# A change to a kernel

A Trainium2 kernel in raw Bass. Each change is traced through the code before it is run; then its result is given, and at the end why.

## The inputs

From the reference program:

~~~python
D_MODEL = 1024
BATCH = 1
SEQ = 256
DEPTH = 2
GRID_W = 64
CTX_LEN = 256
N_MIXERS = 3
N_POOL_LAYERS = len(range(0, DEPTH, N_MIXERS))
N_DIFF_LAYERS = len(range(1, DEPTH, N_MIXERS))
N_NAT_LAYERS = len(range(2, DEPTH, N_MIXERS))
D_FF = ((8 * D_MODEL // 3 + 255) // 256) * 256
N_MOD = 9
POOL_WINDOWS = (2, 4, 8, 16)
POOL_GROUPS = len(POOL_WINDOWS)
POOL_GW = D_MODEL // POOL_GROUPS
DIFF_HEADS = 8
DIFF_HD = D_MODEL // DIFF_HEADS // 2
NAT_HEADS = 16
NAT_HD = D_MODEL // NAT_HEADS
NAT_WIN_ROWS = 8
NAT_WIN_COLS = 16
ROPE_THETA = 10000.0
Q_BLOCK = 128
NORM_EPS = 1e-6
HEAD_DIM = 64
N_A_LAYERS = DEPTH // 2
N_B_LAYERS = DEPTH - N_A_LAYERS
MEM_LEN = 256
MEM_HEADS = 4
MEM_W = MEM_HEADS * HEAD_DIM
RWKV_HEADS = (D_MODEL - MEM_W) // HEAD_DIM
RWKV_W = RWKV_HEADS * HEAD_DIM
DECAY_LORA = 64
AAA_LORA = 64
GATE_LORA = 128
RWKV_SHIFT_W = 3 * RWKV_W + DECAY_LORA + AAA_LORA + GATE_LORA
A_IN_W = RWKV_SHIFT_W + MEM_W
DIL_GROUP_HEADS = 4
BLOCK = 128
def setup_inputs(seed=0):
    out = dict(first_inputs(seed))
    for name, value in second_inputs(seed + 1).items():
        if name != "x":
            out[name + "_2"] = value
    return out
def setup_inputs(seed=0):
    import zlib
    import numpy as np
    out = dict(_drawn_inputs(seed))
    spreads = {}
    factors = {'ffn_pre_norm_2': 4.526,
     'mix_norm_2': 3.098,
     'ffn_post_norm_2': 5.571,
     'mem_norm_2': 8.0,
     'mem_q_norm_2': 8.0,
     'mem_k_norm_2': 8.0,
     'a_w_up_2': 4.593,
     'a_a0_2': 3.288,
     'a_kk_scale_2': 51.008,
     'a_k_a_2': 5.88,
     'a_lnx_g_2': 26.386,
     'a_lnx_b_2': 53.551,
     'b_q_norm_2': 8.0,
     'kv_norm_2': 8.0,
     'kv_k_norm_2': 8.0,
     'rel_bias_2': 12.093}
    for name, (base, spread) in spreads.items():
        noise = np.random.default_rng([zlib.crc32(name.encode()), seed]).standard_normal(out[name].shape)
        drawn = base * np.exp(spread * noise) if base else spread * noise
        out[name] = __import__('jax').numpy.asarray(drawn.astype(out[name].dtype))
    for name, factor in factors.items():
        out[name] = (out[name] * factor).astype(out[name].dtype)
    return out
~~~

## The kernel

This version passes the check below. Parts that the changes do not touch are left out, as marked.

~~~python
import math
from contextlib import ExitStack
import numpy as np
import concourse.bass as bass
from concourse import mybir
D = 1024
KT = D // 128
NX = 256
NTOK = 512
DFF = 2816
GROUPS = DFF // 256
CHUNK = 2048
# ... lines 13 to 27 left out
def vector_columns():
# ... lines 29 to 34 left out
    at, col = {}, 0
# ... lines 36 to 40 left out
def constants():
    p = np.arange(128)
    half = p // 64
# ... lines 44 to 88 left out
    at, col, cols = {}, 0, []
# ... lines 90 to 94 left out
def pool_matrices():
    t, m = np.arange(NX), np.zeros((4, NX, NX), np.float32)
    for g, w in enumerate(POOL_WINDOWS):
        lo, hi = np.clip(t - w // 2, 0, NX - 1), np.clip(t - w // 2 + w - 1, 0, NX - 1)
# ... lines 99 to 123 left out
ADA_PLAN = ((6, 4), (8, 3), (2, 4))
# ... lines 125 to 130 left out
LATE = (5, 7)
def ada_slots(f):
    ahead, per = ADA_PLAN[f]
    return [per + q % (ADA_SLOTS - per) for q in range(ahead)], per
def ada_fills(f, slot):
    ahead, per = ada_slots(f)
# ... lines 137 to 142 left out
FIRST = {}
TILE0 = []
DONE = []
for _kind, _i, _tiles in STREAM:
    FIRST[_kind, _i] = len(DONE)
# ... lines 148 to 158 left out
def pack(a):
    def cols(w, width=256):
# ... lines 161 to 175 left out
    for kind, i, _ in STREAM:
# ... lines 177 to 191 left out
        elif kind == "qkv":
            qkv = cols(a["diff_w_qkv"][0])
# ... lines 194 to 202 left out
    for name, col in at.items():
# ... lines 204 to 218 left out
def build(nc, W, ADA, CB, XT, MEMT, VEC, CST, PM, BT, REL, LAM, W0B, LORA, GUP, OUT, stop=None):
    f32, f32r = mybir.dt.float32, mybir.dt.float32r
    ACT, ALU, AX = mybir.ActivationFunctionType, mybir.AluOpType, mybir.AxisListType
    add, sub, mult, amax = ALU.add, ALU.subtract, ALU.mult, ALU.max
# ... lines 223 to 230 left out
    with ExitStack() as ctx:
        def sb(name, shape, dt=f32):
            return ctx.enter_context(nc.sbuf_tensor(name, shape, dt))
        def sem(name):
            return ctx.enter_context(nc.semaphore(name))
# ... lines 236 to 239 left out
        tsq = sb("tsq", [128, KT * NTOK])
        with nc.sbuf_tensor("hh", [128, KT, NTOK], f32r) as hh, nc.sbuf_tensor("hl", [128, KT, NTOK], f32r) as hl:
            pass
        with nc.sbuf_tensor("off_h", [128, SHIFT], f32), nc.sbuf_tensor("hh2", [128, KT, NTOK], f32r) as hh2, nc.sbuf_tensor("hl2", [128, KT, NTOK], f32r) as hl2:
            pass
        big = sb("big", [128, 2 * KT * NTOK + 64])
        with nc.sbuf_tensor("ah", [128, 2, NTOK], f32r) as ah, nc.sbuf_tensor("al", [128, 2, NTOK], f32r) as al:
            pass
        with nc.sbuf_tensor("off_a", [128, SHIFT], f32), nc.sbuf_tensor("ah2", [128, 2, NTOK], f32r) as ah2, nc.sbuf_tensor("al2", [128, 2, NTOK], f32r) as al2:
            pass
        hid = sb("hid", [128, 4 * NTOK + 64])
        wide, narrow = (hh, hl, ah, al), (hh2, hl2, ah2, al2)
# ... lines 252 to 259 left out
        rstd = sb("rstd", [128, NTOK])
        lamb = sb("lamb", [128, 256])
        cols = sb("cols", [128, 64])
        stay = sb("stay", [128, 20])
        ps_g = ctx.enter_context(nc.psum_tensor("ps_g", [128, 2, 512], f32))
        ps_u = ctx.enter_context(nc.psum_tensor("ps_u", [128, 2, 512], f32))
# ... lines 266 to 269 left out
        def C(name, n=128):
            return cst[:, cat[name]:cat[name] + n]
        ident, ones, blk = C("ident"), C("ones"), C("blk")
        BANK = [ps_g[:, 0, :], ps_g[:, 1, :], ps_u[:, 0, :], ps_u[:, 1, :]]
        HALVES = (slice(0, NX), slice(NX, NTOK))
        MEM_HALF = (HALVES[1], HALVES[0])
        w_here = [sem(f"w_here{s}") for s in range(SLOTS)]
        w_hi, w_lo = sem("w_hi"), sem("w_lo")
        mm_done = sem("mm_done")
        o_free = sem("o_free")
        c_in, c_late, x_in, m_in, pm_in, bt_in, rel_in, lora_in, lam_in = (sem(s) for s in (
            "c_in", "c_late", "x_in", "m_in", "pm_in", "bt_in", "rel_in", "lora_in", "lam_in"))
        nm_sq, nm_sum, nm_std, nm_rstd = sem("nm_sq"), sem("nm_sum"), sem("nm_std"), sem("nm_rstd")
# ... lines 283 to 288 stand in the diff
        act_seq, dve_seq = sem("act_seq"), sem("dve_seq")
        y_hi, y_ready = sem("y_hi"), sem("y_ready")
        pl_mm, pl_copied = sem("pl_mm"), sem("pl_copied")
        lam_sum, lam_exp = sem("lam_sum"), sem("lam_exp")
        me_sq, me_sum, me_std, me_inv, me_t, me_hi, me_ready = (sem(n) for n in (
            "me_sq", "me_sum", "me_std", "me_inv", "me_t", "me_hi", "me_ready"))
        ro_mm, ro_sin, ro_done = sem("ro_mm"), sem("ro_sin"), sem("ro_done")
        sl_sq, sl_sum, sl_std, sl_inv, sl_back, sl_y = (sem(n) for n in ("sl_sq", "sl_sum", "sl_std", "sl_inv", "sl_back", "sl_y"))
        hn_sq, hn_sum, hn_std, hn_inv, hn_back, hn_done = (sem(n) for n in ("hn_sq", "hn_sum", "hn_std", "hn_inv", "hn_back", "hn_done"))
        at_s, at_m, at_e, at_p = sem("at_s"), sem("at_m"), sem("at_e"), sem("at_p")
        at_b = [sem(f"at_b{i}") for i in range(4)]
        at_t, at_c, at_o, at_y = sem("at_t"), sem("at_c"), sem("at_o"), sem("at_y")
        bi_row, bi_sb, bi_dram = sem("bi_row"), sem("bi_sb"), sem("bi_dram")
        rw = {n: sem("rw_" + n) for n in (
            "move", "shift", "lora", "z", "zb", "zs", "a_mm", "a_act", "a_free", "g_mm", "g_act", "sq", "ss", "std", "inv", "back", "kk", "bsq", "bsum", "bout", "bon",
            "cum", "dec", "feat", "tp", "tm", "lp", "lmask", "p", "pm", "t", "ti", "tt", "tit", "mv", "mvx", "tx", "txs", "rp", "rps",
            "lpm", "mp", "mpm", "tib", "gz", "gzs", "s", "ss2", "y", "y_in", "yout", "mean", "cen", "var", "vstd", "vinv", "vback", "fin")}
        q_sq = sem("q_sq")
        out_done = sem("out_done")
# ... lines 308 to 321 left out
        ROWS = [slice(row, row + 4) for row in ADA_ROWS]
# ... lines 323 to 374 left out
        bias = [cut(scr, at, 768, "p (g n) -> p g n", g=3) for at in (8192, 8960, 0, 768)]
# ... lines 376 to 417 left out
        def att_diff(g0):
            units = []
# ... lines 420 to 427 left out
        def att_mem(l):
            units = []
            for h in range(4):
                k, r = HEADS(h)
                for tt in range(2):
                    t = slice(tt * 128, (tt + 1) * 128)
                    units.append(dict(
                        scores=[((slice(0, 128), 0, slice(0, 256)), mem_q[l][r, k, t], mem_k[r, k, :])], width=256, subs=1, nb=2,
                        rows=r, v=[mem_v[:, b, h * 64:(h + 1) * 64] for b in range(2)],
                        y=y_all[r, (6 if l == 0 else 2) + k, t], bias=None))
            return units
        def att_dil():
            units = []
# ... lines 441 to 460 left out
        def qkv_bank(i):
            T = QKV_T0 + i
            return ps_o[:, T % BANKS if i < 4 else 2 + T % 2, :]
# ... lines 464 to 497 left out
        def _(pool):
# ... lines 499 to 504 left out
            def ada_load(b, slot, i=None, per=0):
                at = (b - ADA_B0) * 128
                rows = ADA[at:at + 128, :] if i is None else ADA[ds(i * (per * 128) + at, 128), :]
                pool.dma_start(ada_w[:, slot, :], rows).then_inc(ad_here[slot], 16)
            def ada_loads(f):
                (b0, _), (n, per) = ADA_RANGE[f], ADA_PLAN[f]
                ahead, _ = ada_ahead(f)
                ring = ADA_SLOTS - per
                for b, slot, _ in ahead[:ring]:
                    ada_load(b, slot)
                for s in range(per):
                    ada_load(b0 + n + s, s)
                for b, slot, _ in ahead[ring:]:
                    pool.wait_ge(ad_done, b - ring - ADA_B0 + 1)
                    ada_load(b, slot)
                with pool.Fori(0, GROUPS - 2) as i:
                    for s in range(per):
                        pool.wait_ge(ad_done, i * per + (b0 + n + s - ADA_B0 + 1))
                        ada_load(b0 + n + per + s, s, i, per)
                pool.wait_ge(ad_done, ADA_RANGE[f][1] - ADA_B0)
            ada_loads(0)
            pool.dma_start(pool_m.rearrange("p g b n -> p (g b n)"), PM).then_inc(pm_in, 16)
            ada_loads(1)
            ada_loads(2)
            pool.dma_start(cst[:, cat["cos"]:ncst], CST[:, cat["cos"]:ncst]).then_inc(c_late, 16)
            pool.wait_ge(mm_done, DONE[FIRST["qkv", 0]])
            pool.dma_start(mem_x, MEMT).then_inc(m_in, 16)
            pool.wait_ge(o_free, freed(TILE0[FIRST["ffn", 3]]))
            pool.dma_start(lora, LORA).then_inc(lora_in, 16)
            pool.dma_start(gup, GUP).then_inc(lora_in, 16)
            pool.wait_ge(mm_done, DONE[FIRST["a_in", 0] - 1])
            pool.dma_start(w0b, W0B).then_inc(lora_in, 16)
            pool.wait_ge(o_free, freed(TILE0[FIRST["ffn", 5]]))
            pool.dma_start(mem_x, MEMT).then_inc(m_in, 16)
            pool.dma_start(bt, BT).then_inc(bt_in, 16)
            pool.wait_ge(bi_sb, 3)
            pool.dma_start(bass.AP(bias_rows, 0, [[512, 4], [2048, 3], [1, 512]]), rowb.rearrange("p (g n) -> p g n", g=3)).then_inc(bi_dram, 16)
            pool.wait_ge(bi_dram, 16)
            for u, unit in enumerate(ATT[3]):
                j, tt = unit["bias"]
                if u >= NB:
                    pool.wait_ge(at_m, DIL0 + u - NB + 1)
                pool.dma_start(bias[u % NB], bass.AP(bias_rows, j * 512 + tt * 128, [[1, 128], [2048, 3], [1, 256]])).then_inc(at_b[u % NB], 16)
# ... lines 548 to 550 left out
        def _(act):
            hh, hl, ah, al = wide
            st = {"seq": 0, "k": 0, "t": 0, "h": 0, "hn": 0, "y": 0, "late": []}
            def link(ins):
                st["seq"] += 1
                ins.then_inc(act_seq, 1)
                act.wait_ge(act_seq, st["seq"])
            def split_hi(n, i=None, step=1, per=SLOTS):
                if n >= PADDED:
                    return
                off = 0 if i is None else i
                act.wait_ge(w_here[n % SLOTS], off * (16 * per // SLOTS) + 16 * (n // SLOTS + 1))
                if n >= SLOTS:
                    act.wait_ge(mm_done, off * step + DONE[n - SLOTS])
                nc.scalar.activation(whi[:, n % SLOTS, :], wraw[:, n % SLOTS, :], ACT.Copy).then_inc(w_hi, 1)
            def square(src, N, ready, d):
                ready(act, d)
                nc.scalar.activation(tsq[:, d * NTOK:d * NTOK + N], src(d)[:, 0:N], ACT.Square).then_inc(nm_sq, 1)
            def norm(src, N, B, mode, ready, n, part=None, squared=False, again=False, memory=None, early=False, then=None, o=0, rows=range(KT)):
                k = st["k"]
                st["k"] += not again
                if st["h"]:
                    act.wait_ge(h_ready, st["h"])
                if not again:
                    nc.scalar.activation(cols[:, 61:62], C("eps", 1), ACT.Sqrt)
                    for d in range(0 if not squared else KT, KT):
                        square(src, N, ready, d)
                    if memory is not None or early:
                        split_hi(st["late"].pop())
# ... lines 580 to 607 stand in the diff
                    split_hi(st["late"].pop())
            def late_norm(f, g, ready, read, o):
                k = st["k"]
                st["k"] += 1
                act.wait_ge(h_ready, st["h"])
                nc.scalar.activation(cols[:, 61:62], C("eps", 1), ACT.Sqrt)
                act.wait_ge(mm_done, DONE[read])
                for d in range(KT):
                    ready(act, d)
                    nc.scalar.activation(hh[:, d, o:o + NX], x[:, d, 0:NX], ACT.Identity, scale=g(d)).then_inc(nm_hi, 1)
                    nc.scalar.activation(tsq[:, d * NTOK:d * NTOK + NX], x[:, d, 0:NX], ACT.Square).then_inc(nm_sq, 1)
                st["h"] += KT
                while st["late"]:
                    split_hi(st["late"].pop())
                act.wait_ge(nm_sum, k + 1)
                nc.scalar.activation(rstd[:, 0:NX], late_bank(f), ACT.Sqrt, bias=C("eps", 1), scale=1.0 / D).then_inc(nm_std, 1)
# ... lines 624 to 629 left out
            def memory_std(l):
                act.wait_ge(me_sum, l + 1)
                nc.scalar.activation(rstd[:, NX:NTOK], ps_u[:, 0, 0:NX], ACT.Sqrt, bias=C("eps", 1), scale=1.0 / D).then_inc(me_std, 1)
            def memory_hi(l):
                if l:
                    act.wait_ge(mm_done, DONE[FIRST["ffn", 6] - 1])
                for d in range(KT):
                    act.wait_ge(me_t, l * KT + d + 1)
                    nc.scalar.activation(hh[:, d, MEM_HALF[l]], mem_t[d], ACT.Copy).then_inc(me_hi, 1)
            def memory_out(l, q):
                n = FIRST["memkv", l]
                act.wait_ge(mm_done, DONE[n - 1] + q + 1)
                src = ps_o[:, (TILE0[n] + q) % BANKS, 0:NX]
                dst = mem_k[:, q, :] if q < 2 else mem_v[:, q - 2, :]
                nc.scalar.activation(dst, src, ACT.Copy).then_inc(o_free, 1)
            def ffn(f, N, then=None):
# ... lines 646 to 648 left out
                def silu(done, group, scaled):
# ... lines 650 to 653 left out
                    else:
                        act.wait_ge(mm_done, done)
                    src = gate_scaled if f in LATE else ps_g[:, :, 0:N]
                    nc.scalar.activation(sg[:, :, 0:N], src, ACT.Silu).then_inc(g_act, 1)
                def hidden(group):
                    act.wait_ge(u_mul, group + 1)
                    nc.scalar.activation(ah[:, :, 0:N], tmp[:, :, 0:N], ACT.Copy).then_inc(a_hi, 1)
                per, step, _, _, n_down, n_last = ffn_pass(f)
                if f == 0:
                    act.wait_ge(cb_in, 16)
                    nc.scalar.activation(ada_c, ada_c, ACT.Silu).then_inc(ad_c, 1)
# ... lines 665 to 671 left out
                with act.Fori(0, GROUPS - 1) as i:
# ... lines 673 to 678 left out
                    act.wait_ge(mm_done, i * step + DONE[n_down])
# ... lines 680 to 689 left out
            def head_norm():
                st["hn"] += 1
                act.wait_ge(hn_sum, st["hn"])
                nc.scalar.activation(head_rows, BANK[3][0:16, 0:NX], ACT.Sqrt, bias=C("eps", 1)[0:16], scale=1.0 / 64).then_inc(hn_std, 1)
            def split_y(src, nt, width=NX):
                nc.scalar.activation(hh[:, 0:nt, 0:width], src, ACT.Copy).then_inc(y_hi, 1)
            def attention(a):
                U = ATT[a]
# ... lines 698 to 707 left out
                def exp(u):
                    g, unit = AT0[a] + u, U[u]
# ... lines 710 to 712 left out
                    bank = att_scores(g)
# ... lines 714 to 720 left out
            def subln_root(part):
                act.wait_ge(sl_sum, part + 1)
                nc.scalar.activation(subln_rows[part], subln_sums[part][32:40, 0:NX], ACT.Sqrt, bias=C("eps", 1)[32:40], scale=1.0 / 128).then_inc(sl_std, 1)
            def subln_hi(b):
                act.wait_ge(sl_y, b + 1)
                nc.scalar.activation(hh[:, 2 * b:2 * b + 2, 0:NX], y_all[:, 2 * b:2 * b + 2, :], ACT.Copy).then_inc(y_hi, 1)
            def recurrent_in():
                exp, copy = attention(1)
                n0 = FIRST["a_in", 0]
                for t, i in enumerate(A_IN):
                    act.wait_ge(mm_done, DONE[n0 - 1] + t + 1)
                    if i >= 20:
                        nc.scalar.activation(mem_q[0][:, t, :], in_bank(t), ACT.Copy).then_inc(o_free, 1)
                    else:
# ... lines 735 to 738 left out
                        nc.scalar.activation(proj[:, i, 1:257], in_bank(t), ACT.Identity, scale=stay[:, i:i + 1]).then_inc(o_free, 1)
# ... lines 740 to 743 left out
                    if t == 9:
                        act.wait_ge(rw["ss"], 1)
                        nc.scalar.activation(head_rows, BANK[2][0:16, 0:NX], ACT.Sqrt).then_inc(rw["std"], 1)
# ... lines 747 to 750 left out
                    if t == 11:
                        act.wait_ge(rw["a_mm"], 1)
                        for j in range(RT):
                            nc.scalar.activation(aa[:, j, :], third(A_BANKS, j), ACT.Sigmoid, bias=V("a_a0_2", j)).then_inc(rw["a_act"], 1)
# ... lines 755 to 765 left out
                    if t == 16:
                        act.wait_ge(rw["g_mm"], 1)
                        for j in range(RT):
                            nc.scalar.activation(gg[j], third(G_BANKS, j), ACT.Copy).then_inc(rw["g_act"], 1)
                    if t == 18:
                        act.wait_ge(rw["bsum"], 1)
                        for b in range(3):
                            nc.scalar.activation(kk_sq[:, 2 * b:2 * b + 2, :], G_BANKS[b].rearrange("p (i n) -> p i n", n=NX), ACT.Copy).then_inc(rw["bout"], 1)
            def dilated_in():
# ... lines 775 to 781 left out
                def root(out):
                    st["hn"] += 1
                    act.wait_ge(hn_sum, st["hn"])
                    nc.scalar.activation(head_rows, BANK[2][0:16, 0:NX], ACT.Sqrt, bias=C("eps", 1)[0:16], scale=1.0 / 64).then_inc(hn_std, 1)
                for t, i in enumerate(B_Q):
                    act.wait_ge(mm_done, DONE[n - 1] + t + 1)
                    nc.scalar.activation(q_g[:, i, :] if i < 6 else mem_q[1][:, i - 6, :], q_bank(t), ACT.Copy).then_inc(o_free, 1)
# ... lines 789 to 799 left out
            def dilated_out():
                exp, copy = attention(3)
                for u in range(8):
# ... lines 803 to 805 left out
                    if u == 3:
                        act.wait_ge(at_y, AT0[3])
                        nc.scalar.activation(hh[:, 2:4, 0:NX], y_all[:, 2:4, :], ACT.Copy).then_inc(y_hi, 1)
                    if u == 6:
                        act.wait_ge(at_y, AT0[3] + 4)
                        nc.scalar.activation(hh[:, 0, 0:NX], y_all[:, 0, :], ACT.Copy).then_inc(y_hi, 1)
                copy(7)
                act.wait_ge(at_y, AT0[4])
                nc.scalar.activation(hh[:, 1, 0:NX], y_all[:, 1, :], ACT.Copy).then_inc(y_hi, 1)
# ... lines 815 to 844 left out
            nc.scalar.activation(sc[:], V("c", 0, 16), ACT.Silu).then_inc(ad_silu, 1)
            act.wait_ge(ad_silu, 1)
            nc.scalar.activation(cs[:, :, 0:2], sc[:].rearrange("p (v k) -> p k v", v=2), ACT.Copy).then_inc(ad_hi, 1)
# ... lines 848 to 855 left out
            def pool_copy(u):
                act.wait_ge(pl_mm, u + 1)
                if u >= 4:
                    act.wait_ge(mm_done, DONE[FIRST["pool", 0] - 1] + 2 * ((u - 4) // 2) + 2)
                nc.scalar.activation(pool_z[u % 4], pool_bank(u), ACT.Copy).then_inc(pl_copied, 1)
# ... lines 861 to 873 left out
            nc.scalar.activation(cols[:, 58:60], cols[:, 56:58], ACT.Exp).then_inc(lam_exp, 1)
            diff_attention()
            chunks("wo", 0, late=1)
            hh, hl, ah, al = narrow
# ... lines 878 to 883 left out
            norm(lambda d: x[:, d, :], NX, None, "split", lambda eng, d: eng.wait_ge(nm_t, t_final), FIRST["ffn", 4])
# ... lines 885 to 890 left out
            def decays(i):
# ... lines 892 to 897 left out
                nc.scalar.activation(dinv.rearrange("p (u n) -> p u n", u=2), cum[:, :, 0, :], ACT.Exp, scale=c0).then_inc(rw["dec"], 1)
            def token_major(i):
# ... lines 900 to 907 left out
                nc.scalar.activation(xs[i % 2][:, :, 0:64].rearrange("p (q u) n -> p q u n", q=2), al_, ACT.Copy).then_inc(rw["tm"], 1)
            def mv_out(i):
                act.wait_ge(rw["mv"], i + 1)
                nc.scalar.activation(xs[i % 2][:, :, 64:128], FREE[4][:, 0:256].rearrange(quarters, m=4), ACT.Copy).then_inc(rw["mvx"], 1)
            def tx_out(i):
                act.wait_ge(rw["tx"], i + 1)
                nc.scalar.activation(tx, FREE[0].rearrange(quarters, m=4), ACT.Copy).then_inc(rw["txs"], 1)
# ... lines 915 to 928 left out
            nc.scalar.activation(head_rows, BANK[3][0:16, 0:NX], ACT.Sqrt, bias=C("lnx_eps", 1)[0:16], scale=1.0 / 64).then_inc(rw["vstd"], 1)
            act.wait_ge(at_y, AT0[2])
            for b in (3, 0, 1, 2):
                if b < 3:
                    act.wait_ge(rw["fin"], b + 1)
                nc.scalar.activation(hh[:, 2 * b:2 * b + 2, 0:NX], y_all[:, 2 * b:2 * b + 2, :], ACT.Copy).then_inc(y_hi, 1)
            chunks("a_out", 0, late=1)
            late_norm(5, lambda d: V("ffn_post_norm_2", d), after(FIRST["ffn", 5]), FIRST["a_out", 0] - 1, NX)
            ffn(5, NX)
            memory_squares(1)
            norm(lambda d: x[:, d, :], NX, None, "split", after(FIRST["kv", 0]), FIRST["kv", 0])
            memory_std(1)
            n = FIRST["kv", 0]
            for c in range(6):
                split_hi(n + c + SLOTS)
                if c in (0, 1):
# ... lines 945 to 950 stand in the diff
            chunks("memkv", 1)
            dilated_in()
            dilated_out()
            chunks("b_out", 0, late=1)
            late_norm(7, lambda d: V("ffn_post_norm_2", KT + d), after(FIRST["ffn", 7]), FIRST["b_out", 0] - 1, NX)
            ffn(7, NX)
# ... lines 957 to 963 stand in the diff
                ins.then_inc(dve_seq, 1)
                dve.wait_ge(dve_seq, st["seq"])
            def split_lo(n, i=None, per=SLOTS):
                if n >= PADDED:
                    return
                dve.wait_ge(w_hi, n + 1 if i is None else i * per + (n + 1))
                tt_(wlo[:, n % SLOTS, :], wraw[:, n % SLOTS, :], whi[:, n % SLOTS, :].bitcast(f32), sub).then_inc(w_lo, 1)
            def memory_factor(l):
                dve.wait_ge(me_std, l + 1)
                nc.vector.reciprocal(rstd[:, NX:NTOK], rstd[:, NX:NTOK]).then_inc(me_inv, 1)
            def memory_norm(l):
                dve.wait_ge(me_inv, l + 1)
                dve.wait_ge(h_ready, st["h"])
                for d in range(KT + 3):
                    if d < KT:
                        stt(mem_t[d], mem_x[:, d, :], V("mem_norm_2", KT * l + d), rstd[:, NX:NTOK], mult, mult).then_inc(me_t, 1)
                    if d >= 3:
                        dve.wait_ge(me_hi, l * KT + d - 2)
                        tt_(hl[:, d - 3, MEM_HALF[l]], mem_t[d - 3], hh[:, d - 3, MEM_HALF[l]].bitcast(f32), sub).then_inc(me_ready, 1)
            def norm(src, N, A, B, mode, part=None, again=False, early=False, lag=1, o=0, rows=range(KT)):
                k = st["k"] - again
                st["k"] += not again
                if early:
# ... lines 987 to 1000 stand in the diff
                def rest(d, j):
                    st["hi"] += 1
                    st["h"] += 1
                    dve.wait_ge(nm_hi, st["hi"])
                    t = tsq[:, d * NTOK + j * NX:d * NTOK + (j + 1) * NX]
                    at = slice(o + j * NX, o + (j + 1) * NX)
                    up = hh[:, d, at].bitcast(f32)
                    if B is None:
# ... lines 1009 to 1015 stand in the diff
                    rest(*units[q])
                    if max(ahead, q + 1 + lag) < len(units) and q + 1 + lag >= ahead:
                        scaled(*units[q + 1 + lag])
                while st["late"]:
                    split_lo(st["late"].pop())
            def late_low(g, d, o):
                st["hi"] += 1
                st["h"] += 1
                dve.wait_ge(nm_hi, st["hi"])
                stt(hl[:, d, o:o + NX], x[:, d, 0:NX], g(d, 0), hh[:, d, o:o + NX].bitcast(f32), mult, sub).then_inc(h_ready, 1)
            def late_norm(g, first, o):
# ... lines 1027 to 1030 left out
                while st["late"]:
                    split_lo(st["late"].pop())
                dve.wait_ge(nm_std, k + 1)
                nc.vector.reciprocal(rstd[:, 0:NX], rstd[:, 0:NX]).then_inc(nm_rstd, 1)
                dve.wait_ge(nm_rstd, k + 1)
            def out_tiles(n):
                for q in range(DONE[n] - (DONE[n - 1])):
                    dve.wait_ge(mm_done, DONE[n - 1] + q + 1)
                    yield ps_o[:, (TILE0[n] + q) % 4, :]
            def residual(src, d, N, gate):
                for j in range(N // NX):
                    ins = stt(x[:, d, HALVES[j]], src[:, HALVES[j]], gate(d, j), x[:, d, HALVES[j]], mult, add)
                ins.then_inc(o_free, 1)
            def ffn(f, N, gate, then=None):
# ... lines 1045 to 1049 left out
                factor = over(rstd[:, 0:NX], 2)
                def scale_gate(done, group):
                    dve.wait_ge(mm_done, done)
                    dve.wait_ge(g_act, group)
                    tt_(gate_scaled, ps_g[:, :, 0:NX], factor, mult).then_inc(g_scaled, 1)
                def scale_silu(group):
                    dve.wait_ge(g_act, group + 1)
                    tt_(sg[:, :, 0:NX], sg[:, :, 0:NX], factor, mult).then_inc(s_scaled, 1)
                def product(group, done, late, last=True):
                    if f in LATE:
                        dve.wait_ge(s_scaled, late)
                    dve.wait_ge(mm_done, done)
# ... lines 1062 to 1064 left out
                    tt_(tmp[:, :, 0:N], sg[:, :, 0:N], ps_u[:, :, 0:N], mult).then_inc(u_mul, 1)
# ... lines 1066 to 1068 left out
                def down(n, done):
                    for d in range(KT):
                        dve.wait_ge(mm_done, done + (d + 1))
                        residual(ps_o[:, (TILE0[n] + d) % BANKS, :], d, N, gate)
                ahead, per_ada, fills, b0 = (), 0, (), 0
# ... lines 1074 to 1111 left out
            def ada_block(b, slot, here, i=None, per=0):
                n, off = b - ADA_B0, 0 if i is None else i * per
                dve.wait_ge(ad_here[slot], here if i is None else i * 16 + here)
# ... lines 1115 to 1122 left out
            def ada_out(n, c):
                rows = ada_rows[ROWS[c % 3], 256 * (c // 3):256 * (c // 3 + 1)]
                dve.wait_ge(mm_done, DONE[n])
                nc.vector.tensor_copy(rows, ps_o[0:4, TILE0[n] % BANKS, 0:256]).then_inc(o_free, 1)
# ... lines 1127 to 1146 left out
            def ada_ready():
                st["col"] += 1
                nc.vector.memset(cols[:, 60:61], 0.0).then_inc(ad_col, 1)
                dve.wait_ge(ad_col, st["col"])
# ... lines 1151 to 1180 left out
            def head_squares(*bufs):
                st["hn"] += 1
                dve.wait_ge(o_free, freed(st["tiles"]))
                if st["hn"] > 1:
                    dve.wait_ge(hn_done, st["hn"] - 1)
# ... lines 1186 to 1191 left out
            def head_factors():
                dve.wait_ge(hn_std, st["hn"])
                nc.vector.reciprocal(head_rows, head_rows).then_inc(hn_inv, 1)
# ... lines 1195 to 1212 left out
            def attention(a):
                U = ATT[a]
                def maximum(u):
                    g, unit = AT0[a] + u, U[u]
# ... lines 1217 to 1219 left out
                    bank = att_scores(g)
# ... lines 1221 to 1233 left out
                def normalise(u):
                    g, unit = AT0[a] + u, U[u]
# ... lines 1236 to 1247 left out
                def result(u):
                    g, unit = AT0[a] + u, U[u]
# ... lines 1250 to 1342 left out
            half = lambda d, j: 0.5
# ... lines 1344 to 1372 left out
            hh, hl, ah, al = narrow
# ... lines 1374 to 1599 left out
            for b in (3, 0, 1, 2):
                st["y"] += 1
                dve.wait_ge(y_hi, st["y"])
                tt_(hl[:, 2 * b:2 * b + 2, 0:NX], y_all[:, 2 * b:2 * b + 2, :], hh[:, 2 * b:2 * b + 2, 0:NX].bitcast(f32), sub).then_inc(y_ready, 1)
# ... lines 1604 to 1636 left out
            def dilated_in():
# ... lines 1638 to 1648 left out
                dve.wait_ge(hn_done, st["hn"] - 1)
# ... lines 1650 to 1660 left out
                dve.wait_ge(hn_done, st["hn"] - 1)
# ... lines 1662 to 1675 left out
            def dilated_out():
# ... lines 1677 to 1679 left out
                def low(k):
                    st["y"] += 1
                    dve.wait_ge(y_hi, st["y"])
                    tt_(hl[:, k, 0:NX], y_all[:, k, :], hh[:, k, 0:NX].bitcast(f32), sub).then_inc(y_ready, 1)
# ... lines 1684 to 1703 left out
                for c in range(2):
                    for j in range(4):
                        dve.wait_ge(mm_done, DONE[n + c - 1] + j + 1)
# ... lines 1707 to 1717 left out
        def _(pe):
            hh, hl, ah, al = wide
            st = {"k": 0, "h": 0, "hn": 0, "y": 0, "sums": 0}
            mm = nc.tensor.matmul
            def chunk(n, i=None, per=SLOTS):
                pe.wait_ge(w_lo, n + 1 if i is None else i * per + (n + 1))
# ... lines 1724 to 1726 left out
            def mm3(out, a, b, first, last):
                mm(out, a[1], b[0], start=first, stop=False)
                mm(out, a[0], b[1], start=False, stop=False)
                return mm(out, a[0], b[0], start=False, stop=last)
# ... lines 1731 to 1734 left out
            def sum_squares(N, end):
                for d in range(st["sums"], end):
                    pe.wait_ge(nm_sq, st["k"] * KT + d + 1)
                    ins = mm(ps_g[:, 0, 0:N], ones, tsq[:, d * NTOK:d * NTOK + N], start=d == 0, stop=d == KT - 1)
# ... lines 1739 to 1741 left out
            def norm(N, split=True, part=None, again=False, idle=True):
                if again:
# ... lines 1744 to 1746 left out
                if part is not None:
                    ada_turn()
                if idle:
                    keep_clock(N // 64 - 1 if part is None else 3, BANK[3])
# ... lines 1751 to 1753 left out
            def late_norm():
                st["k"], st["sums"] = st["k"] + 1, 0
                st["h"] += KT
            def late_sums(f):
                pe.wait_ge(o_free, TILE0[FIRST["ffn", f]] + 1)
                for d in range(KT):
                    pe.wait_ge(nm_sq, (st["k"] - 1) * KT + d + 1)
                    ins = mm(late_bank(f), ones, tsq[:, d * NTOK:d * NTOK + NX], start=d == 0, stop=d == KT - 1)
                ins.then_inc(nm_sum, 1)
            def tile(n, q):
                T = TILE0[n] + q
# ... lines 1765 to 1772 stand in the diff
                    out = tile(n, j)
                    for k in range(rows):
                        c = slice(j * 128, (j + 1) * 128)
                        ins = mm3(out[:, 0:N], (w[0][:, k, c], w[1][:, k, c]), (hh[:, k, t0:t0 + N], hl[:, k, t0:t0 + N]), k == 0, k == rows - 1)
                    ins.then_inc(mm_done, 1)
                    if into_x is not None:
                        sum_squares(N, into_x + j + 1 - LAG)
                    if then is not None:
                        then(j)
            def project_first(n, N, of=None, count=2):
                ready = split_input(of or N)
                w = [weights(chunk(n + b), 256) for b in range(count)]
                out = [tile(n + b, j)[:, 0:N] for b in range(count) for j in range(2)]
                for k in range(KT):
                    ready(k)
                    for b in range(count):
                        for j in range(2):
                            c = slice(j * 128, (j + 1) * 128)
                            ins = mm3(out[2 * b + j], (w[b][0][:, k, c], w[b][1][:, k, c]), (hh[:, k, 0:N], hl[:, k, 0:N]), k == 0, k == KT - 1)
                            if k == KT - 1:
                                ins.then_inc(mm_done, 1)
            def project_tokens(n, ntok, t0=0):
                w = weights(chunk(n), 256)
                for q in range(ntok // 128):
                    out, c = tile(n, q), slice(t0 + q * 128, t0 + (q + 1) * 128)
                    for k in range(KT):
                        ins = mm3(out[:, 0:256], (hh[:, k, c], hl[:, k, c]), (w[0][:, k, :], w[1][:, k, :]), k == 0, k == KT - 1)
                    ins.then_inc(mm_done, 1)
            def ffn(f, N, o=0):
                n0, g0 = FIRST["ffn", f], f * GROUPS
                per, _, tiles, n_up, n_down, n_last = ffn_pass(f)
                ready = split_input(N)
# ... lines 1805 to 1820 stand in the diff
                        for k in range(KT):
                            c = slice(j * 128, (j + 1) * 128)
                            ins = mm3(bank[:, j, 0:N], (w[0][:, k, c], w[1][:, k, c]), (hh[:, k, h], hl[:, k, h]), k == 0, k == KT - 1)
                    ins.then_inc(mm_done, 1)
                def down(n, T, group, i=None, last=False):
                    w = weights(chunk(n, i, per), D)
                    pe.wait_ge(a_ready, group + 1)
                    for d in range(KT):
                        pe.wait_ge(o_free, T + (d + 1))
                        for k in range(2):
                            c = slice(d * 128, (d + 1) * 128)
                            ins = mm3(ps_o[:, (TILE0[n] + d) % BANKS, 0:N], (w[0][:, k, c], w[1][:, k, c]), (ah[:, k, 0:N], al[:, k, 0:N]), k == 0, k == 1)
                        ins.then_inc(mm_done, 1)
# ... lines 1834 to 1836 left out
                with pe.Fori(0, GROUPS - 1) as i:
                    if f in LATE:
# ... lines 1839 to 1841 left out
                    half(ps_g, n0 + 2, i)
                    pe.wait_ge(u_mul, i + (g0 + 1))
                    half(ps_u, n_up, i)
                    down(n_down, i * tiles + TILE0[n_down], i + g0, i)
                down(n_last, TILE0[n_last], g0 + GROUPS - 1, last=f < 7)
            def ada(n):
# ... lines 1848 to 1853 left out
                ins.then_inc(mm_done, 1)
# ... lines 1855 to 1859 left out
            def head_sums(nt, idle=2):
                st["hn"] += 1
                keep_clock(idle, BANK[3])
                pe.wait_ge(hn_sq, st["hn"])
# ... lines 1864 to 1866 left out
            def head_spread(nt, banks=BANK):
                pe.wait_ge(hn_inv, st["hn"])
# ... lines 1869 to 1876 left out
            def attention(a):
                U = ATT[a]
                def scores(u):
                    g, unit = AT0[a] + u, U[u]
# ... lines 1881 to 1884 left out
                    bank = att_scores(g)
# ... lines 1886 to 1888 left out
                def flip(u):
                    g, unit = AT0[a] + u, U[u]
# ... lines 1891 to 1896 left out
                def values(u):
                    g, unit = AT0[a] + u, U[u]
# ... lines 1899 to 1910 left out
            def dilated_in():
                scores, flip, values = attention(2)
                n = FIRST["b_q", 0]
                def half(t, h):
# ... lines 1915 to 1919 left out
                    if h:
                        ins.then_inc(mm_done, 1)
# ... lines 1922 to 1933 left out
                ready, w = split_input(NX), weights(chunk(n), 256)
                for j in range(2):
                    pe.wait_ge(o_free, TILE0[n] + j + 3)
                for k in range(KT):
                    ready(k)
                    for j in range(2):
                        c = slice(j * 128, (j + 1) * 128)
                        ins = mm3(q_bank(j), (w[0][:, k, c], w[1][:, k, c]), (hh[:, k, HALVES[1]], hl[:, k, HALVES[1]]), k == 0, k == KT - 1)
                        if k == KT - 1:
                            ins.then_inc(mm_done, 1)
                for t in range(2, 8):
                    half(t, 0)
                    if t == 2:
                        st["hn"] += 1
                        pe.wait_ge(hn_sq, st["hn"])
# ... lines 1949 to 1952 left out
                    if t == 3:
                        pe.wait_ge(hn_done, st["hn"])
# ... lines 1955 to 1967 left out
            def dilated_out():
# ... lines 1969 to 1971 left out
                def part(j, rows):
                    c = slice(128 * j, 128 * (j + 1))
                    for k in rows:
                        ins = mm3(BANK[j][:, 0:NX], (w[0][:, k, c], w[1][:, k, c]), (hh[:, k, 0:NX], hl[:, k, 0:NX]), k == 2, k == 1)
                    return ins
                pe.wait_ge(hn_done, st["hn"])
# ... lines 1978 to 1989 left out
                for j in (0, 1):
                    part(j, (2, 3, 0))
                values(7)
                for j in (2, 3):
                    part(j, (2, 3, 0))
                y_split()
                for j in range(4):
                    part(j, (1,)).then_inc(mm_done, 1)
            def diff_first():
                n = FIRST["qkv", 0]
                ready = split_input(NTOK)
# ... lines 2001 to 2013 stand in the diff
                pe.wait_ge(o_free, QKV_T0 + i + 3)
                if kind[:4] == "rope":
                    made = QKV.index(("q", c, 1) if kind == "rope q" else ("k", c, 1))
                    pe.wait_ge(o_free, freed(QKV_T0 + made + 1))
                    mm(out.rearrange("p (a n) -> p a n", a=2), C("perm"), rope_input(kind, c), start=True, stop=True).then_inc(mm_done, 1)
                    return
                for k in range(KT):
                    if kind == "v":
                        ins = mm3(out[:, 0:256], (hh[:, k, s], hl[:, k, s]), (w[0][:, k, :], w[1][:, k, :]), k == 0, k == KT - 1)
                    else:
                        N = NX if kind == "q" else NTOK
                        ins = mm3(out[:, 0:N], (w[0][:, k, s], w[1][:, k, s]), (hh[:, k, 0:N], hl[:, k, 0:N]), k == 0, k == KT - 1)
                ins.then_inc(mm_done, 1)
            def diff_attention():
                scores, flip, values = attention(0)
                diff_first()
                n = FIRST["qkv", 0] + 2
                w = weights(chunk(n), 256)
                for i in range(4, len(QKV)):
                    diff_tile(i, w)
                    slot = qkv_slot(i)
                    if slot is not None:
# ... lines 2036 to 2067 left out
            def subln_sum(part, h0, h1):
                pe.wait_ge(c_late, 16)
                pe.wait_ge(sl_sq, part + 2)
# ... lines 2071 to 2075 left out
            def subln_back(part, h0, h1):
                pe.wait_ge(sl_inv, part + 1)
# ... lines 2078 to 2083 left out
            def diff_out():
# ... lines 2085 to 2096 left out
                for j in range(2):
# ... lines 2098 to 2100 left out
                    ins.then_inc(mm_done, 1)
# ... lines 2102 to 2116 left out
            def pool_project(u):
# ... lines 2118 to 2120 left out
                for b in range(2):
                    t = slice(s * NX + b * 128, s * NX + (b + 1) * 128)
                    for k in (2 * g, 2 * g + 1):
                        if b == 0:
                            pe.wait_ge(h_ready, pool_h0 + 2 * k + s + 1)
                        ins = mm3(pool_bank(u)[:, b, :], (hh[:, k, t], hl[:, k, t]), (w[0][:, k, :], w[1][:, k, :]), k % 2 == 0, k % 2 == 1)
                ins.then_inc(pl_mm, 1)
            def pool_mean(u):
# ... lines 2129 to 2131 left out
                for j in range(2):
# ... lines 2133 to 2135 left out
                    if s:
                        ins.then_inc(mm_done, 1)
# ... lines 2138 to 2153 left out
            hh, hl, ah, al = narrow
# ... lines 2155 to 2182 left out
            def recurrent_first():
                n = FIRST["a_in", 0]
                ready, w = split_input(NX), weights(chunk(n), 256)
# ... lines 2186 to 2496 left out
~~~

## The check

Each version is built for the chip and then run in the instruction-level simulator with its race detector on. The run must end, and the outputs must be finite and agree with the reference within bounds. A version can fail by a data race, a semaphore race, a deadlock, NaN or inf, wrong values, a read of memory that it has not written, or a refusal by the build. The simulator fills memory that was never written with NaN and refuses most reads of bytes that still belong to an earlier tile. The race detector takes semaphore waits and drains, with what follows from them, as order. Queue order serves between TensorE's matmuls and transposes, except in the row-tile case below; on another engine it does not order a compute instruction's write after an earlier compute instruction's read, whatever the distance. It also counts as data races, when nothing orders them, two engines on one PSUM bank and 32-partition quadrant, reads included; two matmuls from different row tiles of one tiling mode into one bank and quadrant; and two Pool instructions in which different Q7 cores both read or both write the same 16 partitions, the cores being counted from each operand's start partition. A wait on an engine's compute instruction covers its earlier compute instructions. Most reads of SBUF or PSUM bytes last written under another tensor's name are refused, padding included.

## Change 1, to the kernel above

~~~diff
--- before.py
+++ after.py
@@ -283,6 +283,7 @@
         nm_t, nm_hi, h_ready = sem("nm_t"), sem("nm_hi"), sem("h_ready")
         g_act, u_mul, a_hi, a_ready = sem("g_act"), sem("u_mul"), sem("a_hi"), sem("a_ready")
         g_scaled, s_scaled = sem("g_scaled"), sem("s_scaled")
+        nm_std0, nm_rstd0 = sem("nm_std0"), sem("nm_rstd0")
         ad_silu, ad_hi, ad_lo, ad_zero, ad_turn, ad_col = (sem(n) for n in ("ad_silu", "ad_hi", "ad_lo", "ad_zero", "ad_turn", "ad_col"))
         ad_here = [sem(f"ad_here{s}") for s in range(ADA_SLOTS)]
         cb_in, ad_c, ad_left, ad_done = (sem(n) for n in ("cb_in", "ad_c", "ad_left", "ad_done"))
@@ -580,28 +581,34 @@
                     if memory is not None:
                         memory_out(memory, 0)
                     act.wait_ge(nm_sum, k + 1)
-                    nc.scalar.activation(rstd[:, 0:N], ps_g[:, 0, 0:N], ACT.Sqrt, bias=C("eps", 1), scale=1.0 / D).then_inc(nm_std, 1)
+                    by_half = N == NTOK and then is None
+                    if by_half:
+                        nc.scalar.activation(rstd[:, HALVES[0]], ps_g[:, 0, HALVES[0]], ACT.Sqrt, bias=C("eps", 1), scale=1.0 / D).then_inc(nm_std0, 1)
+                    rest = HALVES[1] if by_half else slice(0, N)
+                    nc.scalar.activation(rstd[:, rest], ps_g[:, 0, rest], ACT.Sqrt, bias=C("eps", 1), scale=1.0 / D).then_inc(nm_std, 1)
                 if memory is not None:
                     memory_out(memory, 1)
                 if n and mode == "split":
                     act.wait_ge(mm_done, DONE[n - 1])
                 if part is not None:
                     act.wait_ge(ad_col, (1, 3, 5, 6)[part])
-                for d in rows:
-                    for j in range(N // NX):
-                        st["t"] += 1
-                        if mode == "final":
-                            continue
-                        act.wait_ge(nm_t, st["t"])
-                        src_t = tsq[:, d * NTOK + j * NX:d * NTOK + (j + 1) * NX]
-                        dst = hh[:, d, o + j * NX:o + (j + 1) * NX]
-                        if B is None:
-                            nc.scalar.activation(dst, src_t, ACT.Copy).then_inc(nm_hi, 1)
-                        else:
-                            nc.scalar.activation(dst, src_t, ACT.Identity, bias=B(d, j)).then_inc(nm_hi, 1)
-                        st["h"] += 1
-                        if then is not None:
-                            then(2 * d + j)
+                units = [(d, j) for d in rows for j in range(N // NX)]
+                if N == NTOK and then is None:
+                    units.sort(key=lambda unit: unit[1])
+                for d, j in units:
+                    st["t"] += 1
+                    if mode == "final":
+                        continue
+                    act.wait_ge(nm_t, st["t"])
+                    src_t = tsq[:, d * NTOK + j * NX:d * NTOK + (j + 1) * NX]
+                    dst = hh[:, d, o + j * NX:o + (j + 1) * NX]
+                    if B is None:
+                        nc.scalar.activation(dst, src_t, ACT.Copy).then_inc(nm_hi, 1)
+                    else:
+                        nc.scalar.activation(dst, src_t, ACT.Identity, bias=B(d, j)).then_inc(nm_hi, 1)
+                    st["h"] += 1
+                    if then is not None:
+                        then(2 * d + j)
                     if memory is not None and d % 4 == 3:
                         memory_out(memory, 2 + d // 4)
                 while st["late"]:
@@ -945,6 +952,7 @@
                     norm(lambda d: x[:, d, :], NX, None, "split", None, FIRST["kv", 0], again=True, o=NX, rows=range(4 * c, 4 * c + 4))
                 if c == 3:
                     head_norm()
+            nc.scalar.activation(cols[:, 61:62], C("eps", 1), ACT.Silu)
             memory_hi(1)
             ffn(6, NX)
             norm(lambda d: x[:, d, :], NX, None, "split", after(FIRST["memkv", 1]), FIRST["memkv", 1], memory=1, o=NX)
@@ -957,7 +965,7 @@
         @block.vector
         def _(dve):
             hh, hl, ah, al = wide
-            st = {"seq": 0, "k": 0, "t": 0, "hi": 0, "h": 0, "hn": 0, "y": 0, "back": 0, "col": 0, "late": []}
+            st = {"seq": 0, "k": 0, "t": 0, "hi": 0, "h": 0, "hn": 0, "y": 0, "back": 0, "col": 0, "wide": 0, "late": []}
             stt, tt_, ts_ = nc.vector.scalar_tensor_tensor, nc.vector.tensor_tensor, nc.vector.tensor_scalar
             def link(ins):
                 st["seq"] += 1
@@ -987,14 +995,29 @@
                     split_lo(st["late"].pop())
                 if part:
                     ada_part(part)
-                if not again:
+                by_half = N == NTOK and lag == 1
+                def factor(half):
                     dve.wait_ge(nm_std, k + 1)
-                    nc.vector.reciprocal(rstd[:, 0:N], rstd[:, 0:N]).then_inc(nm_rstd, 1)
+                    nc.vector.reciprocal(rstd[:, half], rstd[:, half]).then_inc(nm_rstd, 1)
+                if by_half:
+                    st["wide"] += 1
+                    dve.wait_ge(nm_std0, st["wide"])
+                    nc.vector.reciprocal(rstd[:, HALVES[0]], rstd[:, HALVES[0]]).then_inc(nm_rstd0, 1)
+                elif not again:
+                    factor(slice(0, N))
                 if part == 0:
                     ada_part(part)
-                dve.wait_ge(nm_rstd, k + 1)
+                if by_half:
+                    dve.wait_ge(nm_rstd0, st["wide"])
+                else:
+                    dve.wait_ge(nm_rstd, k + 1)
                 units = [(d, j) for d in rows for j in range(N // NX)]
+                if by_half:
+                    units.sort(key=lambda unit: unit[1])
                 def scaled(d, j):
+                    if by_half and (d, j) == (0, 1):
+                        factor(HALVES[1])
+                        dve.wait_ge(nm_rstd, k + 1)
                     dst = src(d)[:, HALVES[j]] if mode == "final" else tsq[:, d * NTOK + j * NX:d * NTOK + (j + 1) * NX]
                     stt(dst, src(d)[:, HALVES[j]], A(d, j), rstd[:, HALVES[j]], mult, mult).then_inc(nm_t, 1)
                     st["t"] += 1
@@ -1009,7 +1032,7 @@
                         tt_(hl[:, d, at], t, up, sub).then_inc(h_ready, 1)
                     else:
                         stt(hl[:, d, at], t, B(d, j), up, add, sub).then_inc(h_ready, 1)
-                ahead = len(units) if mode == "final" else max(lag + 1, N // NX + 1)
+                ahead = len(units) if mode == "final" else lag + 1
                 for unit in units[:ahead]:
                     scaled(*unit)
                 for q in range(len(units) if mode == "split" else 0):
@@ -1765,8 +1788,8 @@
                 pe.wait_ge(o_free, T + 1)
                 return ps_o[:, T % 4, :]
             def split_input(N):
-                h0, per = st["h"] - KT * (N // NX), N // NX
-                return lambda k: pe.wait_ge(h_ready, h0 + (k + 1) * per)
+                h0 = st["h"] - KT * (N // NX)
+                return lambda k: pe.wait_ge(h_ready, h0 + k + 1)
             def project(n, N, rows=KT, width=256, t0=0, into_x=None, then=None):
                 w = weights(chunk(n), width)
                 for j in range(width // 128):
@@ -1805,16 +1828,17 @@
                 h = slice(o, o + N)
                 def first_halves():
                     w = [weights(chunk(n), 256) for n in (n0, n0 + 1)]
-                    for k in range(KT):
-                        if f in LATE and k == 4:
-                            late_sums(f)
-                        ready(k)
-                        for b, bank in enumerate((ps_g, ps_u)):
-                            for j in range(2):
-                                c = slice(j * 128, (j + 1) * 128)
-                                ins = mm3(bank[:, j, 0:N], (w[b][0][:, k, c], w[b][1][:, k, c]), (hh[:, k, h], hl[:, k, h]), k == 0, k == KT - 1)
-                            if k == KT - 1:
-                                ins.then_inc(mm_done, 1)
+                    for part, h_, out in ((0, HALVES[0], HALVES[0]), (1, HALVES[1], HALVES[1])) if N == NTOK else ((0, h, HALVES[0]),):
+                        for k in range(KT):
+                            if f in LATE and k == 4:
+                                late_sums(f)
+                            ready(k + KT * part)
+                            for b, bank in enumerate((ps_g, ps_u)):
+                                for j in range(2):
+                                    c = slice(j * 128, (j + 1) * 128)
+                                    ins = mm3(bank[:, j, out], (w[b][0][:, k, c], w[b][1][:, k, c]), (hh[:, k, h_], hl[:, k, h_]), k == 0, k == KT - 1)
+                                if k == KT - 1 and out.stop == N:
+                                    ins.then_inc(mm_done, 1)
                 def half(bank, n, i=None):
                     w = weights(chunk(n, i, per), 256)
                     for j in range(2):
@@ -2001,13 +2025,14 @@
                 w = [weights(chunk(n + b), 256) for b in range(2)]
                 for i in range(4):
                     pe.wait_ge(o_free, QKV_T0 + i + 1)
-                for k in range(KT):
-                    ready(k)
-                    for i in range(4):
-                        b, c, N = i // 2, slice(i % 2 * 128, i % 2 * 128 + 128), NTOK if i // 2 else NX
-                        ins = mm3(qkv_bank(i)[:, 0:N], (w[b][0][:, k, c], w[b][1][:, k, c]), (hh[:, k, 0:N], hl[:, k, 0:N]), k == 0, k == KT - 1)
-                        if k == KT - 1:
-                            ins.then_inc(mm_done, 1)
+                for part, half in enumerate(HALVES):
+                    for k in range(KT):
+                        ready(k + KT * part)
+                        for i in range(2 * part, 4) if part else range(4):
+                            b, c = i // 2, slice(i % 2 * 128, i % 2 * 128 + 128)
+                            ins = mm3(qkv_bank(i)[:, half], (w[b][0][:, k, c], w[b][1][:, k, c]), (hh[:, k, half], hl[:, k, half]), k == 0, k == KT - 1)
+                            if k == KT - 1 and part == b:
+                                ins.then_inc(mm_done, 1)
             def diff_tile(i, w):
                 kind, c, j = QKV[i]
                 out, s = qkv_bank(i), slice(j * 128, (j + 1) * 128)
~~~

### Trace

1. Hunks in order.
 - Semaphores `nm_std0`, `nm_rstd0` are added.
 - ACT `norm`: Sqrt from `ps_g[:, 0]` into `rstd` is cut at column 256 when `N == NTOK and then is None`. The unit loop becomes a flat list, sorted by half under the same condition, and `memory_out` moves inside it.
 - ACT: a Silu into `cols[:, 61:62]` before `memory_hi(1)`.
 - DVE `norm`: a "wide" counter, the reciprocal in two halves when `N == NTOK and lag == 1`, sorted units, `ahead = lag + 1`.
 - PE `split_input`: waits `h0 + k + 1`.
 - PE `first_halves` and `diff_first`: two column passes over the banks.

2. Semaphores of the split root. ACT waits `nm_sum >= k+1`, writes `rstd[:, 0:256]` with `nm_std0 += 1`, then `rstd[:, 256:512]` with `nm_std += 1`. DVE waits `nm_std0` at `st["wide"]`, raised once per wide norm, and `nm_std` at `k + 1` inside `factor`. Per wide norm, `nm_std` and `nm_rstd` still rise once each, so later `k + 1` targets hold, including those in `late_norm`. Only ACT raises `nm_std0` and only DVE raises `nm_rstd0`. The printed semaphores come to about 155 if the hidden ring sizes are small, against the 256 on the core, of which some are reserved; the change adds two.

3. Can a unit of half 1 read `rstd[:, 256:512]` before its reciprocal? Sorted units are (0,0)..(7,0),(0,1)..(7,1). `scaled(0,1)` first calls `factor(HALVES[1])`, which waits `nm_std`, and then `dve.wait_ge(nm_rstd, k + 1)` precedes the `stt`. Half 0 waits `nm_rstd0`. The two reciprocals touch disjoint columns, so ACT's second Sqrt beside DVE's first reciprocal shares no SBUF bytes.

4. Run the DVE pipeline: 16 units, `ahead = 2`. Units 0 and 1 are scaled. At q=0, `rest(0,0)` waits the next `nm_hi`, then units[2] is scaled. At q=6, `rest(6,0)` runs and units[8] = (0,1) is scaled, with the factor just before it. At q=13 units[15] is scaled; q=14 and q=15 scale nothing. ACT unit n waits `nm_t` for the nth scaling and raises `nm_hi` in that order. The cycle closes: ACT issues both Sqrts before any unit, so `nm_std` never waits for unit 8.

5. Do the two conditions agree? ACT tests `then is None`, DVE tests `lag == 1`. The pool norm, whose consumer waits `pool_h0 + 2 * k + s + 1` (interleaved order), needs a `then` on ACT and another lag on DVE. Those call lines are left out. A disagreement would make orders or `nm_std0` counts differ, but no printed line shows one. For N=NX, `max(2, 2)` equals `lag + 1 = 2`, so the narrow norms keep their lookahead.

6. ACT's `memory_out(memory, 2 + d // 4)` now runs per unit. The printed memory call has N=NX, one unit per d, so it fires at d=3 and d=7 as before. With `again` or narrow norms the list equals the former nested order.

7. PSUM bank of the sums. May PE's first matmul write `ps_g[:, 0]` while ACT's second Sqrt reads it? PE waits `h_ready >= h0 + 1`. That comes from DVE's `rest` after `nm_hi`, raised by an ACT instruction behind both Sqrts in ACT's queue. The Trainium skill's PSUM page says ScalarE and VectorE queues are strict FIFO, and a wait on an engine's compute instruction covers its earlier compute instructions. PE is therefore ordered after both reads. The idle matmuls use `BANK[3]`, another bank.

8. `first_halves` with N=512. Part 0 runs k=0..7 into columns 0:256 of four banks with waits h0+1..h0+8; part 1 runs columns 256:512 with h0+9..h0+16. Sorted order makes unit k+8*part exactly (k, part), so each read of `hh` and `hl` follows its write. ACT writing `hh[:, k, 256:512]` meanwhile touches other bytes.
 Part 1's `start=True` clears written-bits of the whole 2 KiB bank. The Trainium skill's PSUM page says the bits are cleared and the data kept. Part 0's group ended at k=7 and no later matmul accumulates onto it, so its sums stay. `mm_done` rises only if `out.stop == N`: 512 in part 1, twice, once for b=0 and once for b=1; for N=256 `out.stop` is 256, also twice. The totals match `DONE`.
 In the narrow case `h_` is `h` with its offset and `late_sums` runs once; LATE is (5, 7), both called with NX.

9. `diff_first`. Part 0 covers i=0..3 on columns 0:256; part 1 covers i=2,3 on columns 256:512. `part == b` increments i=0,1 at the end of part 0 and i=2,3 at the end of part 1: four, in tile order. Tiles 0 and 1 may be drained while PE works in banks of tiles 2 and 3, each tile having its own bank from `T % BANKS`. The restart in part 1 again follows a finished group.
 The last `ready(15)` waits h0+16, so later `diff_tile` reads of all columns are covered. The same holds for `half` in the ffn.

10. Other users of `split_input`. For N=NX, `h0 + k + 1` equals the former `(k + 1) * 1`. `project_first` takes `of or N`, and its calls are left out. With `of=NTOK` and N=NX, it reads columns 0:256 of row k. After a sorted wide norm, or a narrow norm followed by an `again` norm, the first eight units are those rows in order, so h0+k+1 is the exact need.

11. Reuse of buffers. `tsq` is overwritten by `scaled` only after `nm_std0`, which follows `nm_sum` and so PE's reads of the squares. `rstd` is rewritten by the next norm after `act.wait_ge(h_ready, st["h"])`, which covers DVE's last read of either half. Matmul reads of the old `hh` are still guarded by `act.wait_ge(mm_done, DONE[n - 1])`.

12. The Silu writes `cols[:, 61:62]`, the scratch column that the Sqrt warm-ups write, from the loaded `C("eps", 1)`. Earlier ACT writes are covered through `nm_hi` and the later `nm_t` waits in the `again` norms. `memory_hi(1)` follows with Copy, which the Trainium skill lists as filler in every set. Values are unaffected.

13. Weighing. Nothing printed fails. The riskiest new access is PE's early start on `ps_g` and on half 0 of `hh`, closed by `pe.wait_ge(h_ready, h0 + k + 1)` together with the same sort on ACT and DVE. What remains open is the hidden pairing of `then` with `lag`, and hidden callers with NTOK. The forecast is a pass.

Verdict before the run: it passes the check (chance of passing: 84 in 100).

### Result

The version failed with a data race.

~~~text
RaceCondition: Single-core race (core 0)
WRITE(x) without proper synchronization with prior op READ(x) which is DVE instruction #1181, but this WRITE is only synchronized with DVE instructions through #1180. The current op is SDMA packets on SWDGE queue 0 (qPoolDynamic) engines 0,1,2,3,4,5,6,7,8,9,10,11,12,13,14,15 (#132 on engine 0).
Prior Instruction I-3126 : DVE TensorScalarPtr out=[dt.float32@tsq_set+768:[[4096, 128], [1, 256]]] in=[dt.float32@x_set+768:[[4096, 128], [1, 256]], dt.float32@acol_set+67:[[96, 128], [1, 1]], dt.float32@rstd_set+256:[[512, 128], [1, 256]]] op0=AluOpType.mult reverse0=False op1=AluOpType.mult reverse1=False apply_transpose=False is_tensor_scalar_addr=False is_scalar_tensor_tensor=True is_tensor_tensor_scan=False negate_second_output=False  update:S[nm_t]++1
Current Instruction I-292 :  PL DMACopy wait:S[mm_done]>=349 out=[dt.float32@x_set+256:[[4096, 128], [512, 8], [1, 256]]] in=[dt.float32@in_MEMT_set:[[256, 1024], [1, 1], [1, 256]]] queue=qPoolDynamic mode=Copy oob_is_err=True cce_op=AluOpType.bypass single_packet=False ant_dge_precooked=False  update:S[m_in]+=16
~~~

## Trying a fix

The message sets Pool's copy of `MEMT` into `mem_x`, which lies over columns 256:512 of every `x` row, against DVE #1181, a read at `x_set+768`: row 1, half 1, the `stt` of `scaled(1, 1)`. The copy waits `mm_done >= 349`, `DONE[FIRST["qkv", 0]]`. Formerly those tiles waited for all 16 units. In the changed `diff_first`, tiles 0 and 1 are counted after part 0, which waits only `h0 + 8`: `rest(7, 0)`. DVE runs `scaled(0, 1)`, `rest(7, 0)`, then `scaled(1, 1)`, so the last seven reads of half 1 are uncovered. The Pool wait must take the next chunk, tiles 2 and 3, counted after `ready(15)`. Delaying the counts of tiles 0 and 1 would instead undo part of the change. No other printed wait names this count literally; `split_hi` reaches it through `DONE[n - SLOTS]`, for a weight slot that only tiles 0 and 1 read.

~~~diff
--- before.py
+++ after.py
@@ -529,5 +529,5 @@
             ada_loads(2)
             pool.dma_start(cst[:, cat["cos"]:ncst], CST[:, cat["cos"]:ncst]).then_inc(c_late, 16)
-            pool.wait_ge(mm_done, DONE[FIRST["qkv", 0]])
+            pool.wait_ge(mm_done, DONE[FIRST["qkv", 0] + 1])
             pool.dma_start(mem_x, MEMT).then_inc(m_in, 16)
             pool.wait_ge(o_free, freed(TILE0[FIRST["ffn", 3]]))
~~~

The new target is two tiles later, 351, raised behind `h_ready >= h0 + 16`, which covers every `scaled` read of `x`. Nothing in `diff_first` waits for `m_in`, and the new count needs only what 349 needed before the change, so no deadlock is expected. What remains is a left-out drain of tiles 0 or 1 that likewise relied on the whole norm being finished, perhaps through a buffer laid over `tsq`. A pass is likelier than that. Chance of passing: 77 in 100.

The patched version passed the check.

The run confirms that waiting for the second qkv chunk removes the race and that no second fault shows in the check; the patched version was not run on a chip. It is a cure: tiles 2 and 3 follow all 16 units. It gives up only the earlier start of the `mem_x` load after part 0, while both half passes stay. The worry about a left-out drain was a guess, and the run reports no such race. The word "must" above is too strong: a Pool wait on `h_ready` for the sixteenth unit would also order the copy after the reads (not run).

## Why change 1 failed

The message gives the deciding rule: a DMA write must be ordered after every earlier read of its bytes. A chip could be harmed: the Trainium skill's architecture page calls unsynchronised access to the same memory a real hazard, and half 1 of `x` could be normalised from memory rows (not run).

The trace in hindsight. Step 9 is where it went wrong. It noted that `part == b` "increments i=0,1 at the end of part 0" and checked only tile order, PSUM drains, the restart in part 1 and later `diff_tile` reads. It took four increments in tile order as enough, and never listed who waits on that count.

The printed Pool stream has the wait directly before `pool.dma_start(mem_x, MEMT)`. Step 4 had already worked out that `units[8]` is scaled at q=6, so the seven units from (1,1) on are scaled only after `rest(7, 0)`. Putting the two together would have shown half-1 reads still to come when the DMA may start. The alias of `mem_x` is not in the printed code, but a wait on the first qkv tiles has little purpose unless the DMA overwrites something used up to them.

Step 11 listed reuse of `tsq`, `rstd` and `hh` but not of `x`. Step 13's "Nothing printed fails" and its choice of riskiest access fall with this. The unit order in step 4, on which the case turns, holds. The patched version keeps that order and moves only the Pool wait.

To carry over. When a change lets a completion count rise after less of the earlier work than before, find every wait on that count on all queues, DMA issuers included, and recount which earlier reads and writes it still implies.
